# A change to a kernel

A Trainium2 kernel in raw Bass. Each change is traced through the code before it is run; then its result is given, and at the end why.

## The inputs

From the reference program:

~~~python
D_MODEL = 1024
BATCH = 1
SEQ = 256
DEPTH = 2
DEC_BATCH = 8
DEC_SEQ = 4
PAST_LEN = 2048
PAGE_SIZE = 128
MIX_A = D_MODEL // 2
SSM_GROUP = 16
NG_A = MIX_A // SSM_GROUP
SSM_STATE = 64
MIX_B = D_MODEL - MIX_A
HD_B = 64
NH_B = MIX_B // HD_B
CHUNK = 128
MIX_WIDTH = MIX_A + MIX_B
IN_WIDTH = MIX_A + 2 * MIX_B
D_FF = ((8 * D_MODEL // 3 + 63) // 64) * 64
N_EXPERTS = 8
TOP_K = 2
D_FF_EXPERT = D_FF // 2
N_DENSE = (DEPTH + 1) // 2
N_MOE = DEPTH // 2
EPS = 1e-6
DT_MIN = 1e-3
DT_MAX = 1e-1
kernel_name = "hybrid_s5_gmlp_decoder_step"
~~~

The reference program's inputs, by name, type and shape:

~~~text
x_prompt: float32 [1, 256, 1024]
x_sample: float32 [8, 4, 1024]
state_ssm_re: float32 [2, 8, 32, 64]
state_ssm_im: float32 [2, 8, 32, 64]
norm_mix: float32 [2, 1024]
w_in: float32 [2, 1024, 1536]
ssm_a_re: float32 [2, 32, 64]
ssm_a_im: float32 [2, 32, 64]
ssm_log_dt: float32 [2, 32]
ssm_b_re: float32 [2, 32, 64, 16]
ssm_b_im: float32 [2, 32, 64, 16]
ssm_c_re: float32 [2, 32, 16, 64]
ssm_c_im: float32 [2, 32, 16, 64]
ssm_d: float32 [2, 32, 16]
glu_w: float32 [2, 32, 16, 32]
glu_b: float32 [2, 32, 32]
sgu_w: float32 [2, 8, 128, 128]
sgu_b: float32 [2, 8, 128]
sgu_ln_g: float32 [2, 8, 64]
sgu_ln_b: float32 [2, 8, 64]
out_norm_a: float32 [2, 512]
out_norm_b: float32 [2, 512]
w_out: float32 [2, 1024, 1024]
norm_ffn: float32 [2, 1024]
ffn_w_gate: float32 [1, 1024, 2752]
ffn_w_up: float32 [1, 1024, 2752]
ffn_w_down: float32 [1, 2752, 1024]
router_w: float32 [1, 1024, 8]
router_b: float32 [1, 8]
moe_w_gate: float32 [1, 8, 1024, 1376]
moe_w_up: float32 [1, 8, 1024, 1376]
moe_w_down: float32 [1, 8, 1376, 1024]
norm_final: float32 [1024]
~~~

## The kernel

This version passes the check below. Parts that the changes do not touch are left out, as marked.

~~~python
from contextlib import ExitStack
import numpy as np
import concourse.bass as bass
from concourse import mybir
F32 = mybir.dt.float32
F32R = mybir.dt.float32r
I32 = mybir.dt.int32
U32 = mybir.dt.uint32
ALU = mybir.AluOpType
ACT = mybir.ActivationFunctionType
AX = mybir.AxisListType
P = 128
DEPTH = 2
DM = 1024
KT = DM // P
BS, LS = 8, 4
NSAMP = BS * LS
NPROMPT = 256
T = NSAMP + NPROMPT
# ... lines 20 to 23 left out
TILES = [(0, NSAMP), (NSAMP, P), (NSAMP + P, P)]
MIX = DM // 2
MT = MIX // P
IN_W = 3 * MIX
NG, GH, NST = 32, 16, 64
NP = NG // 2
# ... lines 30 to 32 left out
FT = 11
NE = 8
# ... lines 35 to 37 left out
MAXPASS = 3
# ... lines 39 to 51 left out
NCOL = _at
X_OUT = [0, 24]
# ... lines 54 to 63 left out
SLOT = 2 * FF
LEAD = KT
# ... lines 66 to 78 left out
def moe_by_pool(n):
    return n in POOL_LEAD if n < LEAD else (n - LEAD) % PER in POOL_STEPS
# ... lines 81 to 83 left out
def step_of(n, last=None):
# ... lines 85 to 89 left out
def bc(ap, n):
    return ap.unsqueeze(2).to_broadcast([ap.shape[0], ap.shape[1], n])
def rows(kk):
    return P if kk < FT - 1 else FF - P * (FT - 1)
def build(nc, x_d, consts_d, cols_d, misc_d, w_in_d, w_out_d, b_d, c_d, glu_d, ln_d, wst_d, wss_d,
# ... lines 95 to 97 left out
    with ctx:
        def sb(name, n, dt=F32):
            return ctx.enter_context(nc.sbuf_tensor(name, [P, n], dt))
        def sem(name):
            return ctx.enter_context(nc.semaphore(name))
# ... lines 103 to 108 left out
        G = sb("G", KT * IN_W)
# ... lines 110 to 114 left out
        _, wraw_d = over(("gap_raw", 8512, F32), ("wraw_d", SLOT, F32))
        hgb, _, wrnd_d = over(("hgb", 2 * KT * P, F32R), ("gap_rnd", 8512 - 2 * KT * P, F32), ("wrnd_d", SLOT, F32R))
        D = sb("D", FT * DM)
        Md, = over(("Md", 2 * FT * T + KT * T, F32R))
        Me, = over(("Me", 10016, F32R))
        M = sb("M", 11584)
# ... lines 121 to 124 left out
        cols = sb("cols", DEPTH * NCOL + 8)
# ... lines 126 to 132 left out
        eps = sb("eps", 1)
        ni_sb = sb("ni_sb", 1, I32)
        x = xb[:, :].rearrange("p (k t) -> p k t", t=T)
        h = hb[:, :].rearrange("p (k t) -> p k t", t=T)
        ident = consts[:, 0:P]
        upper = consts[:, P:2 * P]
        strict = consts[:, 2 * P:3 * P]
        iota = consts[:, 3 * P:4 * P]
        ones = consts[:, 4 * P:5 * P]
        rw = misc[:, 0:64].rearrange("p (k e) -> p k e", e=NE)
        rb = misc[:, 64:72]
        sbr = M[0:1, 10272:11328].rearrange("p (h t) -> p h t", h=NH)
        wssv = M[0:NSAMP, 11328:11584].rearrange("p (h t) -> p h t", h=NH)
        def col(l, name, i=0, n=1):
            return cols[:, l * NCOL + COLS[name][0] + i:l * NCOL + COLS[name][0] + i + n]
        w_in = G[:, :].rearrange("p (k f) -> p k f", f=IN_W)
        w_out = D[:, 0:KT * DM].rearrange("p (k f) -> p k f", f=DM)
# ... lines 150 to 175 left out
        Kt = M[:, 0:2048].rearrange("p (q s f) -> p q s f", q=MT, s=CH)
        rot = M[:, 2048:4096].rearrange("p (r n c) -> p r n c", r=2, n=NP)
        S = M[:, 4096:6432].rearrange("p (r n c) -> p r n c", r=2, n=NP)
        ua = M[:, 6432:7584].rearrange("p (q t) -> p q t", q=MT)
        ub = M[:, 7584:8736].rearrange("p (q t) -> p q t", q=MT)
        v = M[:, 8736:10272].rearrange("p (t f) -> p t f", t=3)
        sq2 = M[:, 0:KT * T].rearrange("p (k t) -> p k t", t=T)
        hid_h = Md[:, 0:FT * T].rearrange("p (m t) -> p m t", t=T)
# ... lines 184 to 189 stand in the diff
        het_l = Me[:, 7552:8960].rearrange("p (k s) -> p k s", k=FT)
        ye_h, ye_l = Me[:, 6144:7168], Me[:, 7552:8576]
        oh = Me[:, 8960:9728].rearrange("p (t s) -> p t s", t=3)
        sgt = Me[:, 9728:10016]
        he = M[:, 10016:11392]
        gslot = M[:, 11392:11393]
# ... lines 196 to 213 left out
        def dense_chunk(n):
# ... lines 215 to 220 left out
            return "down", kk, 0, rows(kk), DM
        def extent(step):
            return (rows(step[1]), DM) if step[0] == "down" else (P, FF)
        small = G[:, 11008:11168]
        lg = small[:, 0:24].rearrange("p (t e) -> p t e", t=3)
        m8 = small[:, 24:48].rearrange("p (t e) -> p t e", t=3)
        ixf = small[:, 48:72].rearrange("p (t e) -> p t e", t=3)
        mask = small[:, 72:96].rearrange("p (t e) -> p t e", t=3)
        gts = small[:, 96:120].rearrange("p (t e) -> p t e", t=3)
        e1 = small[:, 120:123]
        w0 = small[:, 123:126]
# ... lines 232 to 237 stand in the diff
        pos = postab[:, :].rearrange("p (t i) -> p t i", t=3)
        gat = gatetab[:, :].rearrange("p (t i) -> p t i", t=3)
# ... lines 240 to 245 stand in the diff
        mix_in = sem("mix_in")
        w_in_in = [sem(f"w_in_in{j}") for j in range(PIECES)]
        w_out_in = [sem(f"w_out_in{j}") for j in range(PIECES)]
        raw_in = [sem(f"raw_in{j}") for j in range(NRAW)]
        out_done = sem("out_done")
# ... lines 251 to 261 left out
        sq_ready = sem("sq_ready")
        ms_mm = sem("ms_mm")
        sd_ready = sem("sd_ready")
        h_ready = sem("h_ready")
        xadd = sem("xadd")
# ... lines 267 to 301 left out
        hh_ready = sem("hh_ready")
        hl_ready = sem("hl_ready")
        gu_mm = sem("gu_mm")
        silu_ready = sem("silu_ready")
        hid_ready = sem("hid_ready")
# ... lines 307 to 313 stand in the diff
        d_ready = sem("d_ready")
        e_ready = sem("e_ready")
        mask_ready = sem("mask_ready")
        pos_mm = sem("pos_mm")
        ni_ready = sem("ni_ready")
# ... lines 319 to 337 left out
        dve_chain = sem("dve_chain")
# ... lines 339 to 355 left out
        def _(sp):
            sp.dma_start(x, x_d).then_inc(x_in, 16)
            sp.dma_start(consts[:, :], consts_d).then_inc(const_in, 16)
            sp.dma_start(cols[:, :], cols_d).then_inc(const_in, 16)
            sp.dma_start(misc[:, :], misc_d).then_inc(const_in, 16)
            def load_in(l):
                src = w_in_d[l].rearrange("(k p) f -> p k f", p=P)
                for j, (k0, k1, f) in enumerate([(0, 4, 0), (4, KT, 0), (0, KT, 2 * MIX), (0, KT, MIX)]):
                    sp.dma_start(w_in[:, k0:k1, f:f + MIX], src[:, k0:k1, f:f + MIX]).then_inc(w_in_in[j], 16)
            def load_out(l):
                src = w_out_d[l].rearrange("(k p) f -> p k f", p=P)
                for j in range(PIECES):
                    sp.dma_start(w_out[:, 2 * j:2 * j + 2, :], src[:, 2 * j:2 * j + 2, :]).then_inc(w_out_in[j], 16)
            def raw_free(n):
                wait_low(sp, n - NRAW)
            load_in(0)
            for l in range(DEPTH):
                sp.wait_ge(bt_mm, 8 * (l + 1))
                sp.wait_ge(k_mm, l + 1)
                sp.wait_ge(cp_ready, l + 1)
                sp.wait_ge(rot_ready, l + 1)
                sp.wait_ge(st_ready, 4 * (l + 1))
                load_out(l)
                sp.wait_ge(ub_mm, 4 * (l + 1))
                if l == 0:
                    for n in range(DENSE):
# ... lines 382 to 385 left out
                        if kind == "down":
                            src = ffn_d_d[0, f0 + a * P:f0 + a * P + r, :]
                            dst = raw_slot(n)[0:r, 0:w]
                        else:
                            f0 += 2 * P * a
                            src = (ffn_g_d if kind == "gate" else ffn_u_d)[0].rearrange("(k p) f -> p k f", p=P)
                            if a < MPAIRS:
                                src = src[:, 4 * kh:4 * kh + 4, f0:f0 + 2 * P]
                                dst = raw_slot(n)[:, 0:w].rearrange("p (k f) -> p k f", k=4)
                            else:
                                src = src[:, :, f0:f0 + rows(FT - 1)]
                                dst = raw_slot(n)[:, 0:w].rearrange("p (k f) -> p k f", k=KT)
                        sp.dma_start(dst, src).then_inc(raw_in[n % NRAW], 16)
                    sp.wait_ge(chunk_used, DENSE)
                    load_in(1)
            def load_expert_chunk(e, row, step, n, i=None):
                kind, k = step
                r, w = extent(step)
                src = down_rows[bass.ds(row + k * P, r), :] if kind == "down" else (
                    moe_g_d if kind == "gate" else moe_u_d)[e, k * P:k * P + r, :]
                if n >= NSLOT:
                    sp.wait_ge(w_used, upto(i, 2 * PER, n - NSLOT + 1))
                sp.dma_start(raw_half(n)[0:r, 0:w], src).then_inc(w_in_slot[n % NSLOT], 16)
            for n in range(4):
                load_expert_chunk(0, 0, step_of(n), n)
            sp.wait_ge(y_mm, 4 * DEPTH)
            for n in range(4, 8):
                load_expert_chunk(0, 0, step_of(n), n)
            sp.wait_ge(glu_mm, 4 * DEPTH)
            load_expert_chunk(0, 0, step_of(8), 8)
            sp.wait_ge(ni_ready, 1)
            more = sp.value_load(ni_sb[0:1, 0:1], min_val=NE // 2 - 1, max_val=MAXPASS * NE // 2 - 1)
            def load_pair(i, last):
                experts = [(i * 2 + e) % NE for e in range(2 if last else 3)]
                rows_at = [sp.snap(experts[e] * FF) for e in range(2)]
                for n in range(NSLOT, NSLOT + 2 * PER - (PER - len(LAST_STEPS) + 1 if last else 0)):
                    step = step_of(n, LEAD + PER if last else None)
                    e = (n - LEAD) // PER + (step[0] == "gate")
                    load_expert_chunk(experts[e], rows_at[e % 2], step, n, i)
            with sp.Fori(0, more) as i:
# ... lines 426 to 432 stand in the diff
        def _(pool):
            n_chain = [0]
            def link(ins):
                n_chain[0] += 1
                ins.then_inc(pool_chain, 1)
                pool.wait_ge(pool_chain, n_chain[0])
            def low(n):
# ... lines 440 to 442 left out
                pool.tensor_tensor(lo[0:r, 0:w], raw_slot(n)[0:r, 0:w], hi[0:r, 0:w].bitcast(F32),
                                   ALU.subtract).then_inc(lo_pool, 1)
            def moe_low(n, i=None, last=None):
                r, w = extent(step_of(n, last))
                hi, lo = halves(n)
                pool.wait_ge(w_hi, upto(i, 2 * PER, n + 1))
                pool.tensor_tensor(lo[0:r, 0:w], raw_half(n)[0:r, 0:w], hi[0:r, 0:w].bitcast(F32),
                                   ALU.subtract).then_inc(w_lo_pool, 1)
            for l in range(DEPTH):
# ... lines 452 to 459 left out
                pool.dma_start(M[0:NSAMP, 11328:11584], wss_d[l]).then_inc(mix_in, 16)
                pool.dma_start(M[0:1, 10272:11328], sbias_d[l:l + 1, :]).then_inc(mix_in, 16)
                for r in range(2):
                    pool.dma_start(S[:, r, :, 0:NCS], h0_d[l, :, r]).then_inc(mix_in, 16)
                pool.memset(M[:, 0:2048], 0.0).then_inc(set_ready, 1)
# ... lines 465 to 514 left out
                pool.dma_start(vn_d[l], v[0:NSAMP, 0, :]).then_inc(vn_out, 16)
# ... lines 516 to 521 left out
            pool.wait_ge(fin_out, 32 * DEPTH)
            pool.wait_ge(vn_out, 16 * DEPTH)
# ... lines 524 to 526 left out
            pool.wait_ge(ni_ready, 1)
# ... lines 528 to 536 left out
        def _(act):
            def squares(src, dst, k0, wait):
                for k in range(src.shape[1]):
                    wait(k)
                    act.activation(dst[:, k0 + k, :], src[:, k, :], ACT.Square).then_inc(sq_ready, 1)
            def root(n, b, width, slot):
                act.wait_ge(ms_mm, n + 1)
                act.activation(rs[:, slot * T:(slot + 1) * T], bank(b), ACT.Sqrt, bias=eps[:, 0:1],
                               scale=1.0 / width).then_inc(sd_ready, 1)
            def high(n):
# ... lines 547 to 550 left out
                act.activation(split_slot(n)[0][0:r, 0:w], raw_slot(n)[0:r, 0:w], ACT.Copy).then_inc(hi_done, 1)
            def moe_high(n, i=None, last=None):
                r, w = extent(step_of(n, last))
                act.wait_ge(w_in_slot[n % NSLOT], upto(i, 16 * (2 * PER // NSLOT), 16 * (n // NSLOT + 1)))
                act.activation(halves(n)[0][0:r, 0:w], raw_half(n)[0:r, 0:w], ACT.Copy).then_inc(w_hi, 1)
            def hidden_act(hf, p):
# ... lines 557 to 562 left out
                act.activation(buf, ps[0:r, 4 * (p % 2):4 * (p % 2) + nb, 0:T], ACT.Silu).then_inc(silu_ready, 1)
                act.wait_ge(hid_ready, n + 1)
                act.activation(hid_h[0:r, 2 * p:2 * p + nb, :], buf, ACT.Copy).then_inc(hidh_ready, 1)
            act.wait_ge(dve_chain, 1)
            for l in range(DEPTH):
# ... lines 568 to 570 left out
                else:
                    squares(x, h, 0, lambda k: act.wait_ge(xadd, X_DENSE[1] + k + 1))
# ... lines 573 to 576 left out
                act.activation(sv(0), col(l, "log_dt", 0, 16), ACT.Exp).then_inc(dt_ready, 1)
                act.wait_ge(th_ready, l + 1)
                act.activation(sv(3), sv(1), ACT.Exp)
                act.activation(sv(4), sv(1), ACT.Exp, scale=float(CH)).then_inc(mag_ready, 1)
# ... lines 581 to 583 left out
                for q in range(MT):
                    act.wait_ge(ua_mm, 4 * l + q + 1)
                    act.activation(ua[:, q, :], bank(q), ACT.Copy).then_inc(ua_ready, 1)
# ... lines 587 to 596 left out
                for t, (_, n) in enumerate(TILES):
                    act.wait_ge(v_mm, 3 * l + t + 1)
                    act.activation(v[0:n, t, :], ps[0:n, t, :], ACT.Gelu_apprx_tanh).then_inc(v_ready, 1)
                for n in range(2 * MT):
                    r, q = divmod(n, MT)
                    act.wait_ge(bt_mm, 8 * l + n + 1)
                    act.activation(BT[:, r, 4 * q:4 * q + 4, :],
                                   ps[:, n % 4, :].rearrange("p (n s) -> p n s", n=4),
                                   ACT.Copy).then_inc(bt_ready, 1)
# ... lines 606 to 611 left out
                for q in range(MT):
                    act.wait_ge(ub_mm, 4 * l + q + 1)
                    act.activation(ub[:, q, :], bank(q), ACT.Gelu_apprx_tanh).then_inc(ub_ready, 1)
                for q in range(MT):
                    act.wait_ge(y_mm, 4 * l + q + 1)
                    act.activation(ua[:, q, :], bank((q + 1) % 4), ACT.Gelu_apprx_tanh).then_inc(y_ready, 1)
                for q in range(MT):
# ... lines 619 to 621 left out
                    act.activation(sg[:, (q % 2) * T:(q % 2 + 1) * T], bank(2 if q % 2 == 0 else 0),
                                   ACT.Tanh, bias=hb2[:, 4 * l + q:4 * l + q + 1],
                                   scale=0.5).then_inc(th2_ready, 1)
                squares(ub, h, MT, lambda k: act.wait_ge(yb_ready, 4 * l + k + 1))
                squares(ua, h, 0, lambda k: act.wait_ge(ya_ready, 4 * l + k + 1))
                root(4 * l + 1, 4, MIX, 1)
                root(4 * l + 2, 5, MIX, 0)
                if l == 0:
                    high(0)
# ... lines 631 to 639 stand in the diff
                    act.wait_ge(wo_mm, 8)
                    for n in range(5, DENSE + NSPLIT):
                        if n >= NSPLIT:
                            hf, c = divmod(n - NSPLIT, HALF_CHUNKS)
                            if c < 4 * MPAIRS and c % 4 == 3:
                                hidden_act(hf, c // 4)
                            elif c == 4 * MPAIRS + 1:
# ... lines 647 to 660 stand in the diff
                return ps[:, (4, 3, 5, 4)[r], :].rearrange("p (k s) -> p k s", s=2 * P)
            for r in range(4):
                act.wait_ge(gather_mm, r + 1)
                both = ps[:, 3 + r, :].rearrange("p (k s) -> p k s", s=2 * P)
                act.activation(hg_h[0][:, 2 * r:2 * r + 2, :], both[:, :, 0:P], ACT.Copy)
                act.activation(hg_h[1][:, 2 * r:2 * r + 2, :], both[:, :, P:2 * P], ACT.Copy).then_inc(hgh_ready, 1)
            for n in range(LEAD, LEAD + ACT_AHEAD):
                moe_high(n)
            act.wait_ge(ni_ready, 1)
            more = act.value_load(ni_sb[0:1, 0:1], min_val=NE // 2 - 1, max_val=MAXPASS * NE // 2 - 1)
            def one(i, a, last, final):
                n0, steps, end = expert(a, last)
                d0 = steps.index(("down", 0))
                ends = LEAD + PER if final else None
                for q in range(len(steps)):
                    if q == 0:
                        act.wait_ge(w_used, upto(i, 2 * PER, n0))
                        for b, (f0, f1) in enumerate(FCH):
                            act.activation(he[:, f0:f1], ps[:, b, 0:f1 - f0], ACT.Silu).then_inc(esilu_ready, 1)
                    if q == KT and a == 1 and not last:
                        act.wait_ge(w_used, upto(i, 2 * PER, n0 + KT))
                        act.activation(hg_h[1], stage, ACT.Copy).then_inc(hgbh_ready, 1)
# ... lines 683 to 692 left out
                    if a == 0 and not final and q - d0 in (5, 6, 9, 10):
                        r = (5, 6, 9, 10).index(q - d0)
                        act.wait_ge(gather_mm, i * 4 + 4 + r + 1)
                        act.activation(stage[:, 2 * r:2 * r + 2, :], gathered(r)[:, :, P:2 * P], ACT.Copy)
                        act.activation(hg_h[0][:, 2 * r:2 * r + 2, :], gathered(r)[:, :, 0:P], ACT.Copy).then_inc(hgh_ready, 1)
                    if q == d0 + FT:
                        output_act(i, a, n0 + q)
                    if (n := n0 + q + ACT_AHEAD) < (ends + len(LAST_STEPS) if final else n + 1):
                        moe_high(n, i, ends)
                if last:
                    output_act(i, a, n0 + len(steps))
            def output_act(i, a, used):
                act.wait_ge(w_used, upto(i, 2 * PER, used))
                act.wait_ge(sgt_ready, each(i, a, 1, 1))
                for b in range(2):
                    act.activation(ye_h[:, 512 * b:512 * b + 512], ps[:, 6 + b, :], ACT.Copy,
                                   scale=gslot).then_inc(yeh_ready, 1)
            with act.Fori(0, more) as i:
                for a in range(2):
                    one(i, a, False, False)
            for a in range(2):
# ... lines 714 to 720 stand in the diff
                for k in range(n):
                    pe.wait_ge(sq_ready, need + k + 1)
                    mm = pe.matmul(bank(b), ones, src[:, k0 + k, :], start=(k == 0), stop=(k == n - 1))
                mm.then_inc(ms_mm, 1)
            def split_mm(out, w_hi, w_lo, x_hi, x_lo, start, stop):
# ... lines 726 to 729 left out
            for l in range(DEPTH):
                mean_sum(h, 0, KT, 0, 24 * l)
                for q in range(MT):
                    for k in range(KT):
                        if q == 0:
                            pe.wait_ge(h_ready, 24 * l + k + 1)
                            pe.wait_ge(w_in_in[k // 4], 16 * (l + 1))
                        mm = pe.matmul(bank(q), w_in[:, k, q * P:(q + 1) * P], h[:, k, :],
# ... lines 738 to 788 left out
                for ft in range(MT):
                    for hh in range(2):
# ... lines 791 to 800 left out
                        for t in range(1, 3):
                            t0 = TILES[t][0]
# ... lines 803 to 806 left out
                for q in range(MT):
# ... lines 808 to 812 left out
                    for s in range(CH):
                        pe.matmul(yv[:, :, s:CH], Kt[:, q, s, :], uv[:, :, 0:CH - s],
                                  start=(s == 0), stop=False, skip_group_check=True)
                    for r in range(2):
                        for j in range(CH):
                            for pp in range(4):
                                n = 4 * q + pp
                                mm = pe.matmul(yv[32 * pp:32 * pp + 32, :, j], CPX[:, r, n, j + 1, :],
                                               S[:, r, n, 0:NCH], start=False,
                                               stop=(r == 1), skip_group_check=True)
                    mm.then_inc(y_mm, 1)
                for q in range(MT):
                    pe.wait_ge(y_ready, 4 * (l + 1))
                    if q >= 2:
                        pe.wait_ge(ya_ready, 4 * l + q - 1)
                    for z in range(2):
                        b = [1, 2][z] if q % 2 == 0 else [3, 0][z]
                        mm = pe.matmul(bank(b), glu[:, q, z, :], ua[:, q, :], start=True, stop=True)
                    mm.then_inc(glu_mm, 1)
# ... lines 832 to 849 stand in the diff
                            if p >= 2:
                                pe.wait_ge(hid_ready, (MPAIRS + 1) * hf + p - 1)
                            elif hf:
                                pe.wait_ge(xadd, X_DENSE[0] + 4 * (p + 1))
                            nb, r, nk = (2, P, 4) if p < MPAIRS else (1, rows(FT - 1), KT)
                            for z in range(2):
                                for k0 in range(0, KT, nk):
# ... lines 857 to 859 left out
                                    for m in range(nb):
                                        for k in range(nk):
                                            if n == 0 and m == 0 or n == 1 and m == 0:
                                                pe.wait_ge(hl_ready, k0 + k + 1)
                                            f = slice(m * P, m * P + r)
                                            mm = split_mm(ps[0:r, 4 * (p % 2) + 2 * z + m, 0:T],
# ... lines 866 to 870 left out
                        for kk in range(FT):
# ... lines 872 to 875 left out
                            for m in range(KT):
                                if kk == 0 and m % 4 == 0:
                                    pe.wait_ge(hid_ready, (MPAIRS + 1) * hf + MPAIRS + m // 4)
                                f = slice(m * P, (m + 1) * P)
                                mm = split_mm(bank(m), w_hi[0:r, f], w_lo[0:r, f], hid_h[0:r, kk, :],
                                              hid_l[0:r, kk, :], kk == 0, kk == FT - 1)
                                if kk == FT - 1 and m < KT - 1:
# ... lines 883 to 900 stand in the diff
                    lhs = strict[0:w, 0:n] if u == t else ones[0:w, 0:n]
                    pe.matmul(ps[0:n, 7, 8 * t:8 * t + 8], lhs, mask[0:w, u, :], start=(u == 0), stop=(u == t))
            for u, (_, w) in enumerate(TILES):
                mm = pe.matmul(ps[:, 7, 24:32], ones[0:w, :], mask[0:w, u, :], start=(u == 0), stop=(u == 2))
            mm.then_inc(pos_mm, 1)
            pe.wait_ge(tokl_ready, 6)
            def gather(r, b):
                for k in (2 * r, 2 * r + 1):
                    for t in (1, 2, 0):
                        n = TILES[t][1]
                        for z, part in enumerate((tok_h, tok_l)):
                            mm = pe.matmul(bank(b, 2 * P, (k % 2) * 2 * P), part[0:n, t, k * P:(k + 1) * P],
                                           oh[0:n, t, :], start=(t == 1 and z == 0), stop=(t == 0 and z == 1))
                mm.then_inc(gather_mm, 1)
            def gate_or_up(n, i, hg, k, b0):
                wait_halves(pe, n, i)
                w_hi, w_lo = halves(n)
                for b, (f0, f1) in enumerate(FCH):
                    o = ps[:, b0 + b, 0:f1 - f0]
# ... lines 920 to 927 left out
            def scatter(k, i, a, gathers):
# ... lines 929 to 935 left out
                elif k >= 5:
                    pe.wait_ge(xadd, each(i, a, 8, X_MOE + k - 1))
# ... lines 938 to 940 left out
                pe.matmul(bank(b), ye_l[:, f], sgt, start=False, stop=True).then_inc(sc_mm, 1)
# ... lines 942 to 948 left out
            pe.wait_ge(ni_ready, 1)
            more = pe.value_load(ni_sb[0:1, 0:1], min_val=NE // 2 - 1, max_val=MAXPASS * NE // 2 - 1)
            def one(i, a, last, final):
                n0, steps, _ = expert(a, last)
                gathers = a == 0 and not final
                for q, (kind, k) in enumerate(steps):
                    if q == 0:
                        pe.wait_ge(xadd, each(i, a, 8, X_MOE - 8 + 3))
# ... lines 957 to 974 left out
                    if kind == "down":
                        if k == 0:
                            pe.wait_ge(xadd, each(i, a, 8, X_MOE))
# ... lines 978 to 991 left out
                        if k == 1:
                            pe.wait_ge(goh_ready, each(i, a, 1, 1))
                            for t in (1, 2, 0):
                                t0, n = TILES[t]
# ... lines 996 to 1019 left out
        def _(dve):
            n_chain = [0]
            def link(ins):
                n_chain[0] += 1
                ins.then_inc(dve_chain, 1)
                dve.wait_ge(dve_chain, n_chain[0])
            def tt(o, a, b, op):
                return dve.tensor_tensor(o, a, b, op)
            def normalise(n, slot, pairs):
                dve.wait_ge(sd_ready, n)
                r = rs[:, slot * T:(slot + 1) * T]
                link(dve.reciprocal(r, r))
                for dst, src, gain in pairs:
                    dve.scalar_tensor_tensor(dst, src, gain, r, ALU.mult, ALU.mult).then_inc(h_ready, 1)
            def add_to_x(k, b):
                tt(x[:, k, :], x[:, k, :], bank(b), ALU.add).then_inc(xadd, 1)
            def low(n):
# ... lines 1037 to 1039 left out
                tt(lo[0:r, 0:w], raw_slot(n)[0:r, 0:w], hi[0:r, 0:w].bitcast(F32), ALU.subtract).then_inc(lo_dve, 1)
            def moe_low(n, i=None, last=None):
                r, w = extent(step_of(n, last))
                hi, lo = halves(n)
                dve.wait_ge(w_hi, upto(i, 2 * PER, n + 1))
                tt(lo[0:r, 0:w], raw_half(n)[0:r, 0:w], hi[0:r, 0:w].bitcast(F32), ALU.subtract).then_inc(w_lo_dve, 1)
            def hidden_dve(hf, p):
# ... lines 1047 to 1051 left out
                tt(buf, buf, ps[0:r, b0:b0 + nb, 0:T], ALU.mult).then_inc(hid_ready, 1)
                dve.wait_ge(hidh_ready, n + 1)
                tt(hid_l[0:r, 2 * p:2 * p + nb, :], buf, hid_h[0:r, 2 * p:2 * p + nb, :].bitcast(F32),
                   ALU.subtract).then_inc(hidl_ready, 1)
# ... lines 1056 to 1059 left out
            for l in range(DEPTH):
# ... lines 1061 to 1073 left out
                dve.tensor_scalar(sv(6), sv(6), TWO_PI / 4, None, ALU.add).then_inc(ang_ready, 1)
# ... lines 1075 to 1144 left out
                for t, (_, n) in enumerate(TILES):
# ... lines 1146 to 1148 left out
                    tt(v[0:n, t, :], v[0:n, t, :], lnb[0:n, :], ALU.add).then_inc(vn_ready, 1)
# ... lines 1150 to 1167 left out
                for q in range(MT):
# ... lines 1169 to 1191 left out
                    tt(oi, oi, v4(tmp), ALU.add).then_inc(st_ready, 1)
# ... lines 1193 to 1206 left out
                for ft in range(MT):
                    dve.wait_ge(sgu_mm, 4 * l + ft + 1)
                    dve.wait_ge(ub_ready, 4 * l + ft + 1)
                    tt(ub[:, ft, :], ub[:, ft, :], bank(4 + ft), ALU.mult).then_inc(yb_ready, 1)
                for q in range(MT):
                    dve.wait_ge(th2_ready, 4 * l + q + 1)
                    s_ = sg[:, (q % 2) * T:(q % 2 + 1) * T]
                    link(dve.tensor_scalar(s_, s_, 0.5, 0.5, ALU.mult, ALU.add))
                    dve.scalar_tensor_tensor(ua[:, q, :], bank(1 if q % 2 == 0 else 3), col(l, "glu_b1", q), s_,
                                             ALU.add, ALU.mult).then_inc(ya_ready, 1)
                dve.wait_ge(ya_ready, 4 * (l + 1))
                dve.wait_ge(yb_ready, 4 * (l + 1))
                for slot, n in ((1, 2), (0, 3)):
                    dve.wait_ge(sd_ready, 4 * l + n)
                    last = dve.reciprocal(rs[:, slot * T:(slot + 1) * T], rs[:, slot * T:(slot + 1) * T])
                link(last)
                for k in range(KT):
                    src, gain = (ua, "out_norm_a") if k < MT else (ub, "out_norm_b")
                    slot = 0 if k < MT else 1
                    dve.scalar_tensor_tensor(h[:, k, :], src[:, k % MT, :], col(l, gain, k % MT),
                                             rs[:, slot * T:(slot + 1) * T],
                                             ALU.mult, ALU.mult).then_inc(h_ready, 1)
# ... lines 1229 to 1239 stand in the diff
                        tt(h_l[:, k, :], h[:, k, :], h_h[:, k, :].bitcast(F32), ALU.subtract).then_inc(hl_ready, 1)
                    for n in range(5, DENSE + NSPLIT):
                        if n >= NSPLIT:
                            hf, c = divmod(n - NSPLIT, HALF_CHUNKS)
                            if c < 4 * MPAIRS and c % 4 == 3:
# ... lines 1245 to 1247 left out
                            elif c == HALF_CHUNKS - 1:
                                for m in range(KT):
                                    if m < KT - 1:
                                        dve.wait_ge(dn_mm, (KT - 1) * hf + m + 1)
                                    else:
                                        dve.wait_ge(chunk_used, HALF_CHUNKS * (hf + 1))
                                    dve.wait_ge(xadd, X_DENSE[0] + 8 * hf)
                                    add_to_x(m, m)
# ... lines 1256 to 1321 stand in the diff
                        last = dve.tensor_scalar(oh[0:n, t, a * P:(a + 1) * P], iota[0:n, :],
                                                 pos[0:n, t, bass.ds(i + a, 1)], None, ALU.is_equal)
                last.then_inc(oh_ready, 1)
            def gated_one_hots(i):
                for t, (_, n) in enumerate(TILES):
                    last = dve.tensor_scalar(goh[0:n, t, :], iota[0:n, :], pos[0:n, t, bass.ds(i, 1)],
                                             gat[0:n, t, bass.ds(i, 1)], ALU.is_equal, ALU.mult)
                last.then_inc(goh_ready, 1)
            def output_dve(i, a):
                for b in range(2):
                    f = slice(512 * b, 512 * b + 512)
                    dve.wait_ge(yeh_ready, each(i, a, 2, b + 1))
                    dve.scalar_tensor_tensor(ye_l[:, f], ps[:, 6 + b, :], gslot, ye_h[:, f].bitcast(F32),
                                             ALU.mult, ALU.subtract).then_inc(yel_ready, 1)
            def add_scattered(k, i, a):
                dve.wait_ge(sc_mm, each(i, a, 8, k + 1))
# ... lines 1338 to 1343 stand in the diff
                dve.wait_ge(hgh_ready, r + 1)
                tt(hg_l[0][:, k, :], both[:, :, 0:P], hg_h[0][:, k, :].bitcast(F32), ALU.subtract).then_inc(hgl_ready, 1)
                last = tt(hg_l[1][:, k, :], both[:, :, P:2 * P], hg_h[1][:, k, :].bitcast(F32), ALU.subtract)
            last.then_inc(hgbl_ready, 1)
            for n in range(LEAD, LEAD + LOW_AHEAD):
                if not moe_by_pool(n):
                    moe_low(n)
            dve.wait_ge(ni_ready, 1)
            more = dve.value_load(ni_sb[0:1, 0:1], min_val=NE // 2 - 1, max_val=MAXPASS * NE // 2 - 1)
            def one(i, a, last, final):
                n0, steps, _ = expert(a, last)
                d0 = steps.index(("down", 0))
                gathers = a == 0 and not final
                ends = LEAD + PER if final else None
                for q in range(len(steps)):
# ... lines 1359 to 1363 left out
                    if q == KT:
                        for b, (f0, f1) in enumerate(FCH):
# ... lines 1366 to 1370 left out
                            tt(he[:, f0:f1], he[:, f0:f1], ps[:, 3 + b, 0:f1 - f0], ALU.mult).then_inc(he_ready, 1)
                    if q == KT + 1 and a == 1 and not last:
                        dve.wait_ge(hgbh_ready, i + 1)
                        tt(hg_l[1], stage, hg_h[1].bitcast(F32), ALU.subtract).then_inc(hgbl_ready, 1)
# ... lines 1375 to 1386 left out
                    if q == d0 + 2:
                        dve.wait_ge(gtr_mm, each(i, a, 1, 1))
                        dve.tensor_reduce(gslot, bank(3), AX.X, ALU.add)
                        dve.tensor_scalar(sgt, bank(3), 0.0, None, ALU.is_gt).then_inc(sgt_ready, 1)
                    if gathers and q - d0 in (5, 6, 9, 10):
                        r = (5, 6, 9, 10).index(q - d0)
                        k = slice(2 * r, 2 * r + 2)
                        both = ps[:, (4, 3, 5, 4)[r], :].rearrange("p (k s) -> p k s", s=2 * P)
                        dve.wait_ge(hgh_ready, i * 4 + 4 + r + 1)
                        tt(hg_l[0][:, k, :], both[:, :, 0:P], hg_h[0][:, k, :].bitcast(F32),
                           ALU.subtract).then_inc(hgl_ready, 1)
# ... lines 1398 to 1403 left out
                    if not moe_by_pool(n) and (not final or n < ends + len(LAST_STEPS)):
                        moe_low(n, i, ends)
# ... lines 1406 to 1408 left out
                    add_scattered(m, i, a)
            with dve.Fori(0, more) as i:
                for a in range(2):
                    one(i, a, False, False)
# ... lines 1413 to 1419 stand in the diff
def _pair_blocks(a):
    out = np.zeros((P, NP, 2 * GH), np.float32)
    for g in range(2):
        out[g * NST:(g + 1) * NST, :, g * GH:(g + 1) * GH] = a[g::2].transpose(1, 0, 2)
# ... lines 1424 to 1426 left out
def kernel(**inputs):
# ... lines 1428 to 1431 left out
    tokens = np.concatenate([w["x_sample"].reshape(NSAMP, DM), w["x_prompt"].reshape(NPROMPT, DM)])
    d = {}
    d["x"] = tokens.T.reshape(KT, P, T).transpose(1, 0, 2)
# ... lines 1435 to 1438 left out
    cols = []
# ... lines 1440 to 1491 left out
    sp = np.asarray(res["out_sp"]).reshape(DEPTH, 2, NST, 2, NP)
    ss = np.asarray(res["out_ss"]).reshape(DEPTH, 2, NST, 2, NP, BS)
    sp = sp.transpose(3, 0, 4, 1, 2).reshape(2, DEPTH, 1, NG, NST)
# ... lines 1495 to 1499 left out
~~~

## The check

Each version is built for the chip and then run in the instruction-level simulator with its race detector on. The run must end, and the outputs must be finite and agree with the reference within bounds. A version can fail by a data race, a semaphore race, a deadlock, NaN or inf, wrong values, a read of memory that it has not written, or a refusal by the build. The simulator fills memory that was never written with NaN and refuses most reads of bytes that still belong to an earlier tile.

## Change 1, to the kernel above

~~~diff
--- before.py
+++ after.py
@@ -184,6 +184,7 @@
         hid_l = Md[:, FT * T:2 * FT * T].rearrange("p (m t) -> p m t", t=T)
         h_h = Md[:, 2 * FT * T:].rearrange("p (k t) -> p k t", t=T)
         h_l = hbr[:, :].rearrange("p (k t) -> p k t", t=T)
+        xg = M[:, 6144:6144 + KT * T].rearrange("p (k t) -> p k t", t=T)
         tok_h = Me[:, 0:3072].rearrange("p (t f) -> p t f", t=3)
         tok_l = Me[:, 3072:6144].rearrange("p (t f) -> p t f", t=3)
         het_h = Me[:, 6144:7552].rearrange("p (k s) -> p k s", k=FT)
@@ -232,6 +233,11 @@
         w1 = small[:, 126:129]
         cn = small[:, 129:132]
         r8 = small[:, 136:160].rearrange("p (t e) -> p t e", t=3)
+        first = G[:, 11352:11376].rearrange("p (t e) -> p t e", t=3)
+        place = G[:, 11376:11400].rearrange("p (t e) -> p t e", t=3)
+        rms = G[:, 11400:11403]
+        inv = G[:, 11404:11407]
+        warm = G[:, 11408:11409]
         ixv = G[:, 11168:11192].bitcast(U32).rearrange("p (t e) -> p t e", t=3)
         postab = G[:, 11192:11192 + 3 * TAB]
         gatetab = G[:, 11272:11272 + 3 * TAB]
@@ -240,6 +246,9 @@
         ps = ctx.enter_context(nc.psum_tensor("ps", [P, 8, 512], F32))
         def bank(b, n=T, at=0):
             return ps[:, b, at:at + n]
+        def tok_bank(n):
+            t, half = divmod(n, 2)
+            return ps[0:TILES[t][1], (2, 1, 3, 4, 5, 6)[n], :], slice(half * 512, half * 512 + 512)
         x_in = sem("x_in")
         const_in = sem("const_in")
         prep_in = sem("prep_in")
@@ -307,7 +316,10 @@
         hidh_ready = sem("hidh_ready")
         hidl_ready = sem("hidl_ready")
         dn_mm = sem("dn_mm")
+        xg_ready = sem("xg_ready")
         lg_mm = sem("lg_mm")
+        rms_ready = sem("rms_ready")
+        inv_ready = sem("inv_ready")
         htok_mm = sem("htok_mm")
         tokh_ready = sem("tokh_ready")
         tokl_ready = sem("tokl_ready")
@@ -426,7 +438,7 @@
                 load_pair(i, False)
             load_pair(more, True)
             for k in range(KT):
-                sp.wait_ge(h_ready, 48 + k + 1)
+                sp.wait_ge(h_ready, 40 + k + 1)
                 sp.dma_start(y_d[:, k, :], h[:, k, :]).then_inc(out_done, 16)
             sp.wait_ge(out_done, 16 * KT)
         @block.gpsimd
@@ -631,9 +643,16 @@
                     act.wait_ge(y_mm, 4)
                     for n in range(1, 5):
                         high(n)
-                squares(x, sq2, 0, lambda k: act.wait_ge(xadd, X_OUT[l] + k + 1))
-                root(4 * l + 3, 6, DM, 0)
+                if l:
+                    for n in range(4):
+                        moe_high(n)
+                for k in range(KT):
+                    act.wait_ge(xadd, X_OUT[l] + k + 1)
+                    act.activation(sq2[:, k, :], x[:, k, :], ACT.Square).then_inc(sq_ready, 1)
+                    if l and k < 4:
+                        moe_high(k + 4)
                 if l == 0:
+                    root(3, 6, DM, 0)
                     for k in range(KT):
                         act.wait_ge(h_ready, 16 + k + 1)
                         act.activation(h_h[:, k, :], h[:, k, :], ACT.Copy).then_inc(hh_ready, 1)
@@ -647,14 +666,15 @@
                                 hidden_act(hf, MPAIRS)
                         if n < DENSE:
                             high(n)
-            for n in range(LEAD):
-                moe_high(n)
+            act.wait_ge(lg_mm, 1)
+            act.activation(rms, ps[:, 7, 24:27], ACT.Sqrt, bias=eps[:, 0:1], scale=1.0 / DM).then_inc(rms_ready, 1)
+            act.activation(warm, eps[:, 0:1], ACT.Exp)
             act.wait_ge(vn_out, 32)
+            act.wait_ge(inv_ready, 1)
             for n in range(6):
-                t = n // 2
-                act.wait_ge(htok_mm, n + 1)
-                act.activation(tok_h[0:TILES[t][1], t, (n % 2) * 512:(n % 2 + 1) * 512],
-                               ps[0:TILES[t][1], n + 1, :], ACT.Copy).then_inc(tokh_ready, 1)
+                src, f = tok_bank(n)
+                t, w = n // 2, TILES[n // 2][1]
+                act.activation(tok_h[0:w, t, f], src, ACT.Copy, scale=inv[0:w, t:t + 1]).then_inc(tokh_ready, 1)
             act.wait_ge(d_ready, 1)
             act.activation(e1, cn, ACT.Exp).then_inc(e_ready, 1)
             def gathered(r):
@@ -714,7 +734,7 @@
                 one(more, a, a == 1, True)
             act.wait_ge(xadd, 16 * more + (X_MOE + 16))
             squares(x, h, 0, lambda k: None)
-            root(8, 0, DM, 0)
+            root(7, 0, DM, 0)
         @block.tensor
         def _(pe):
             def mean_sum(src, k0, n, b, need):
@@ -832,18 +852,37 @@
                 pe.wait_ge(yb_ready, 4 * (l + 1))
                 mean_sum(h, MT, MT, 4, 24 * l + 8)
                 mean_sum(h, 0, MT, 5, 24 * l + 12)
+                def route(k):
+                    pe.wait_ge(xg_ready, k + 1)
+                    pe.wait_ge(sq_ready, 24 * l + 16 + k + 1)
+                    for t in range(3) if k < 4 else (1, 2):
+                        out, _ = tok_bank(2 * t + k // 4)
+                        t0, n = TILES[t]
+                        pe.transpose(out[:, (k % 4) * P:(k % 4 + 1) * P], xg[:, k, t0:t0 + n], ident)
+                    for t in (1, 0, 2):
+                        t0 = TILES[t][0] if t else 0
+                        pe.matmul(ps[:, 7, 8 * t:8 * t + 8], xg[:, k, t0:t0 + P], rw[:, k, :],
+                                  start=(k == 0 and t == 1), stop=(k == KT - 1), skip_group_check=True)
+                    for t in range(3):
+                        t0 = TILES[t][0] if t else 0
+                        mm = pe.matmul(ps[:, 7, 24 + t:25 + t], sq2[:, k, t0:t0 + P], ones[:, 0:1],
+                                       start=False, stop=(k == KT - 1), skip_group_check=True)
+                    return mm
+                banks = 2 if l else 4
                 for m in range(KT):
-                    if m >= 4:
-                        pe.wait_ge(xadd, X_OUT[l] + m - 3)
+                    if m >= banks:
+                        pe.wait_ge(xadd, X_OUT[l] + m - banks + 1)
                     for k in range(KT):
                         if m == 0:
                             pe.wait_ge(h_ready, 24 * l + 8 + k + 1)
                             pe.wait_ge(w_out_in[k // 2], 16 * (l + 1))
-                        mm = pe.matmul(bank(m % 4), w_out[:, k, m * P:(m + 1) * P], h[:, k, :],
+                        mm = pe.matmul(bank(m % banks), w_out[:, k, m * P:(m + 1) * P], h[:, k, :],
                                        start=(k == 0), stop=(k == KT - 1))
                     mm.then_inc(wo_mm, 1)
-                mean_sum(sq2, 0, KT, 6, 24 * l + 16)
+                    if l and m:
+                        route(m - 1)
                 if l == 0:
+                    mean_sum(sq2, 0, KT, 6, 16)
                     for hf in range(2):
                         n = HALF_CHUNKS * hf
                         for p in range(MPAIRS + 1):
@@ -883,18 +922,11 @@
                                     mm.then_inc(dn_mm, 1)
                             mm.then_inc(chunk_used, 1)
                             n += 1
-            pe.wait_ge(h_ready, 48)
-            for t, (t0, n) in enumerate(TILES):
-                for k in range(KT):
-                    mm = pe.matmul(ps[0:n, 0, 8 * t:8 * t + 8], h[:, k, t0:t0 + n], rw[:, k, :],
-                                   start=(k == 0), stop=(k == KT - 1))
-            mm.then_inc(lg_mm, 1)
-            for n in range(6):
-                t0, w = TILES[n // 2]
-                for k in range(4):
-                    mm = pe.transpose(ps[0:w, n + 1, k * P:(k + 1) * P], h[:, 4 * (n % 2) + k, t0:t0 + w], ident)
-                mm.then_inc(htok_mm, 1)
-            pe.wait_ge(mask_ready, 3)
+            pe.wait_ge(xg_ready, KT)
+            for k in range(4, KT):
+                pe.transpose(tok_bank(1)[0][:, (k % 4) * P:(k % 4 + 1) * P], xg[:, k, 0:NSAMP], ident)
+            route(KT - 1).then_inc(lg_mm, 1)
+            pe.wait_ge(mask_ready, 1)
             for t, (t0, n) in enumerate(TILES):
                 for u in range(t + 1):
                     w = TILES[u][1]
@@ -1229,11 +1261,23 @@
                 for n in range(0 if l else 5):
                     if not by_pool(n):
                         low(n)
+                if l:
+                    for ap in (small[:, :], postab[:, :], gatetab[:, :]):
+                        last = dve.memset(ap, 0.0)
+                    link(last)
+                    lows = [n for n in range(LEAD) if not moe_by_pool(n)]
                 for m in range(KT):
                     dve.wait_ge(wo_mm, 8 * l + m + 1)
-                    add_to_x(m, m % 4)
-                dve.wait_ge(xadd, X_OUT[l] + 8)
-                normalise(4 * l + 4, 0, [(h[:, k, :], x[:, k, :], col(l, "norm_ffn", k)) for k in range(KT)])
+                    add_to_x(m, m % (2 if l else 4))
+                    if l:
+                        dve.wait_ge(xadd, X_OUT[1] + m + 1)
+                        dve.tensor_scalar(xg[:, m, :], x[:, m, :], col(1, "norm_ffn", m), None,
+                                          ALU.mult).then_inc(xg_ready, 1)
+                        if m < len(lows):
+                            moe_low(lows[m])
+                if l == 0:
+                    dve.wait_ge(xadd, X_OUT[0] + 8)
+                    normalise(4, 0, [(h[:, k, :], x[:, k, :], col(0, "norm_ffn", k)) for k in range(KT)])
                 if l == 0:
                     for k in range(KT):
                         dve.wait_ge(hh_ready, k + 1)
@@ -1256,66 +1300,35 @@
                         if n < DENSE and not by_pool(n):
                             low(n)
                     dve.wait_ge(xadd, X_DENSE[1] + 8)
-            for ap in (small[:, :], postab[:, :], gatetab[:, :]):
-                last = dve.memset(ap, 0.0)
-            link(last)
-            for n in range(LEAD):
-                if not moe_by_pool(n):
-                    moe_low(n)
-            dve.wait_ge(lg_mm, 1)
-            for t, (_, n) in enumerate(TILES):
-                last = tt(lg[0:n, t, :], ps[0:n, 0, 8 * t:8 * t + 8], rb[0:n, :], ALU.add)
-            link(last)
-            for t, (_, n) in enumerate(TILES):
-                last = dve.max(m8[0:n, t, :], lg[0:n, t, :])
-            link(last)
-            for t, (_, n) in enumerate(TILES):
-                dve.max_index(ixv[0:n, t, :], m8[0:n, t, :], lg[0:n, t, :])
-            tt(cn, m8[:, :, 1], m8[:, :, 0], ALU.subtract).then_inc(d_ready, 1)
-            dve.wait_ge(e_ready, 1)
-            dve.wait_ge(d_ready, 1)
-            link(dve.tensor_scalar(w0, e1, 1.0, None, ALU.add))
-            link(dve.reciprocal(w0, w0))
-            link(tt(w1, w0, e1, ALU.mult))
-            i8 = iota[:, 0:NE]
-            for t, (_, n) in enumerate(TILES):
-                last = dve.tensor_copy(ixf[0:n, t, 0:2], ixv[0:n, t, 0:2])
-            link(last)
-            for t, (_, n) in enumerate(TILES):
-                i0, i1 = ixf[0:n, t, 0:1], ixf[0:n, t, 1:2]
-                dve.tensor_scalar(mask[0:n, t, :], i8[0:n, :], i0, None, ALU.is_equal)
-                last = dve.tensor_scalar(r8[0:n, t, :], i8[0:n, :], i1, None, ALU.is_equal)
-            link(last)
-            for t, (_, n) in enumerate(TILES):
-                tt(mask[0:n, t, :], mask[0:n, t, :], r8[0:n, t, :], ALU.add).then_inc(mask_ready, 1)
-            for t, (_, n) in enumerate(TILES):
-                last = dve.tensor_scalar(gts[0:n, t, :], i8[0:n, :], ixf[0:n, t, 0:1], w0[0:n, t:t + 1],
-                                         ALU.is_equal, ALU.mult)
-            link(last)
-            for t, (_, n) in enumerate(TILES):
-                last = dve.scalar_tensor_tensor(gts[0:n, t, :], r8[0:n, t, :], w1[0:n, t:t + 1], gts[0:n, t, :],
+            dve.wait_ge(rms_ready, 1)
+            dve.reciprocal(inv, rms).then_inc(inv_ready, 1)
+            dve.wait_ge(inv_ready, 1)
+            for t in range(3):
+                last = dve.scalar_tensor_tensor(lg[:, t, :], ps[:, 7, 8 * t:8 * t + 8], inv[:, t:t + 1], rb,
                                                 ALU.mult, ALU.add)
             link(last)
+            for t in range(3):
+                last = dve.max(m8[:, t, :], lg[:, t, :])
+            link(last)
+            for t in range(3):
+                dve.max_index(ixv[:, t, :], m8[:, t, :], lg[:, t, :])
+            tt(cn, m8[:, :, 1], m8[:, :, 0], ALU.subtract).then_inc(d_ready, 1)
+            dve.wait_ge(d_ready, 1)
+            link(dve.tensor_copy(ixf[:, :, 0:2], ixv[:, :, 0:2]))
+            i8 = iota[:, 0:NE].unsqueeze(1).to_broadcast([P, 3, NE])
+            tt(first, i8, bc(ixf[:, :, 0], NE), ALU.is_equal)
+            link(tt(r8, i8, bc(ixf[:, :, 1], NE), ALU.is_equal))
+            tt(mask, first, r8, ALU.add).then_inc(mask_ready, 1)
+            dve.wait_ge(mask_ready, 1)
+            link(dve.tensor_scalar(place, mask, 1000.0, -1000.0, ALU.mult, ALU.add))
             for n in range(6):
-                t, f = n // 2, slice((n % 2) * 512, (n % 2 + 1) * 512)
-                w = TILES[t][1]
+                src, f = tok_bank(n)
+                t, w = n // 2, TILES[n // 2][1]
                 dve.wait_ge(tokh_ready, n + 1)
-                tt(tok_l[0:w, t, f], ps[0:w, n + 1, :], tok_h[0:w, t, f].bitcast(F32),
-                   ALU.subtract).then_inc(tokl_ready, 1)
-            dve.wait_ge(mask_ready, 3)
+                dve.scalar_tensor_tensor(tok_l[0:w, t, f], src, inv[0:w, t:t + 1], tok_h[0:w, t, f].bitcast(F32),
+                                         ALU.mult, ALU.subtract).then_inc(tokl_ready, 1)
             dve.wait_ge(pos_mm, 1)
-            link(dve.tensor_reduce(cn[:, 0:1], ps[:, 7, 24:32], AX.X, ALU.max))
-            dve.tensor_scalar(cn[:, 1:2], cn[:, 0:1], 128.0, 4.0, ALU.is_gt, ALU.mult)
-            link(dve.tensor_scalar(cn[:, 2:3], cn[:, 0:1], 256.0, 4.0, ALU.is_gt, ALU.mult))
-            link(tt(cn[:, 1:2], cn[:, 1:2], cn[:, 2:3], ALU.add))
-            dve.tensor_scalar(ni_sb[:, :], cn[:, 1:2], 3.0, None, ALU.add).then_inc(ni_ready, 1)
-            for t, (_, n) in enumerate(TILES):
-                link(dve.tensor_scalar(r8[0:n, t, :], mask[0:n, t, :], 1000.0, -1000.0, ALU.mult, ALU.add))
-                link(tt(r8[0:n, t, :], r8[0:n, t, :], ps[0:n, 7, 8 * t:8 * t + 8], ALU.add))
-                for r in range(MAXPASS):
-                    dve.tensor_scalar(pos[0:n, t, NE * r:NE * r + NE], r8[0:n, t, :], -128.0 * r, None, ALU.add)
-                    last = dve.tensor_copy(gat[0:n, t, NE * r:NE * r + NE], gts[0:n, t, :])
-            link(last)
+            link(tt(pos[:, :, 0:NE], place, ps[:, 7, 0:24].rearrange("p (t e) -> p t e", t=3), ALU.add))
             def one_hots(i):
                 for a in range(2):
                     for t, (_, n) in enumerate(TILES):
@@ -1338,6 +1351,23 @@
                 dve.wait_ge(xadd, each(i, a, 8, X_MOE - 8 + k + 1))
                 add_to_x(k, SCATTER_BANK[k])
             one_hots(0)
+            link(dve.tensor_reduce(cn[:, 0:1], ps[:, 7, 24:32], AX.X, ALU.max))
+            dve.tensor_scalar(cn[:, 1:2], cn[:, 0:1], 128.0, 4.0, ALU.is_gt, ALU.mult)
+            link(dve.tensor_scalar(cn[:, 2:3], cn[:, 0:1], 256.0, 4.0, ALU.is_gt, ALU.mult))
+            link(tt(cn[:, 1:2], cn[:, 1:2], cn[:, 2:3], ALU.add))
+            dve.tensor_scalar(ni_sb[:, :], cn[:, 1:2], 3.0, None, ALU.add).then_inc(ni_ready, 1)
+            for r in range(1, MAXPASS):
+                dve.tensor_scalar(pos[:, :, NE * r:NE * r + NE], pos[:, :, 0:NE], -128.0 * r, None, ALU.add)
+            dve.wait_ge(e_ready, 1)
+            link(dve.tensor_scalar(w0, e1, 1.0, None, ALU.add))
+            link(dve.reciprocal(w0, w0))
+            link(tt(w1, w0, e1, ALU.mult))
+            tt(gts, first, bc(w0, NE), ALU.mult)
+            link(tt(r8, r8, bc(w1, NE), ALU.mult))
+            link(tt(gts, gts, r8, ALU.add))
+            for r in range(MAXPASS):
+                last = dve.tensor_copy(gat[:, :, NE * r:NE * r + NE], gts)
+            link(last)
             for r in range(4):
                 both = ps[:, 3 + r, :].rearrange("p (k s) -> p k s", s=2 * P)
                 k = slice(2 * r, 2 * r + 2)
@@ -1413,7 +1443,7 @@
             for a in range(2):
                 one(more, a, a == 1, True)
             dve.wait_ge(xadd, 16 * more + (X_MOE + 16))
-            normalise(9, 0, [(h[:, k, :], x[:, k, :], cols[:, DEPTH * NCOL + k:DEPTH * NCOL + k + 1])
+            normalise(8, 0, [(h[:, k, :], x[:, k, :], cols[:, DEPTH * NCOL + k:DEPTH * NCOL + k + 1])
                              for k in range(KT)])
 def _by_feature(a, n):
     return a.reshape(n, P).T
~~~

### Trace

1. Hunks in order.
 - Views: `xg` = M[6144:8448]; `first`, `place`, `rms`, `inv`, `warm` in G[11352:11409].
 - `tok_bank`: banks 2, 1, 3, 4, 5, 6. New semaphores `xg_ready`, `rms_ready`, `inv_ready`.
 - SP: final `h_ready` base becomes 40.
 - ACT: in layer 1 `moe_high(0..7)` moves around the squares; root(7) is dropped there; `rms` and a warming Exp are added; `tok_h` is scaled by `inv`; the final root is 7.
 - PE: `route`, two output banks in layer 1, router sums in bank 7, `mask_ready` 1.
 - DVE: memsets and lows move earlier, `xg` is written, router arithmetic is batched, the count and gate arithmetic moves behind `one_hots(0)`; the final normalise is 8.

2. Counts. Layer 0 gives `ms_mm` 4 and layer 1 now gives 3, so the final sum is the eighth; root(7) waits for 8. `sd_ready` likewise reaches 8 for `normalise(8, ...)`. `h_ready` is 24 + 16 = 40 before the final eight, matching `40 + k + 1`. `sq_ready` still gains eight in layer 1, so `24 * l + 16 + k + 1` runs 41 to 48. These agree.

3. Does `xg` overwrite something live? M[6144:8448] covers the end of S, all of `ua`, and `ub` up to 8448; `v` starts at 8736. The first `xg` write follows `wo_mm` 9. PE issues that product after `h_ready`, whose DVE writes consumed `ua` and `ub`; ACT's squares of them preceded `sd_ready`, and the S products preceded `y_mm`. `sq2` ends at 2304, so it does not touch `xg`. `tok_h` later covers `sq2`, but waits through `inv_ready`, `rms_ready` and `lg_mm`. Any state DMA that reads S is in left-out lines. No printed conflict appears.

4. Output loop, layer 1, two banks. m=0 and m=1 use banks 0 and 1. m=2 waits `xadd` X_OUT+1, which is the add of m=0; m=7 waits X_OUT+6, the add of m=5, also bank 1. Route(0) runs after product 1 and waits `xg_ready` 1 and square 41. Its transposes write banks 2, 3 and 5; for k≥4 banks 4 and 6. Banks 4 and 5 held mean sums, already read by ACT before the `sd_ready` that leads to `h_ready`. Bank 1 gets `tok_bank(1)` only after `pe.wait_ge(xg_ready, KT)`, behind the last add. No collision remains.

5. Bank 7. The only start is `k == 0 and t == 1`, the first product there. The Trainium skill's PSUM page says such a product clears the whole bank over the quadrants written, and that later products without the flag overwrite where bits are clear and add where set. Columns 8:16, then 0:8, 16:24, then 24..26 therefore begin clean and accumulate over k=0..7. All outputs span 128 partitions, so `lg` and `rms` read written data. Earlier bank 7 contents (`sgu`) were read before `yb_ready`, which PE waited for.

6. The position products reuse bank 7 after `mask_ready` 1. DVE's `lg` reads finished before the mask, and ACT's `rms` read finished before `inv`. For t=0 only 32 rows are rewritten, while `pos` is added over 128 rows. Rows 32..127 keep finite logits, since `start` clears bits and not data, and `one_hots` reads only [0:n]. Stale but harmless.

7. Can moving the expert conversions deadlock? DVE's `moe_low(lows[m])` waits for ACT's high part. ACT issues 0..3 first, then k+4 after each square k. When DVE has done `xadd` m+1, ACT can reach chunk m+4 (up to 7). So `lows[m] <= m + 4` is enough, which holds if the pool takes at most four of eight; POOL_LEAD is left out. The places of `halves(n)` are also left out, so whether any overlaps `w_out` cannot be settled here.

8. DVE chain. `inv` waits on itself; `lg`, `max` and `ixf` are linked. `first` has no increment, but `r8` behind it is linked and the queue is FIFO in the printed use. `mask` is waited before `place`. Memset of small, `postab` and `gatetab` (G up to 11344 if TAB is 24) follows the `ub_ready` waits, hence the last reads of those `w_in` columns. The new names start at 11352.

9. Tokens. `tok_h` uses `scale=inv[0:w, t:t + 1]`, a per-partition scalar legal for ACT. `tok_l` computes src·inv − tok_h after `tokh_ready` n+1, so ACT and DVE are on different banks. The gather waits for `tokl_ready` 6 before rewriting banks 3 to 6.

10. Moved block and its waits. `cn` is written by `tt(cn, m8[:, :, 1], m8[:, :, 0], ALU.subtract).then_inc(d_ready, 1)`. ACT reads all three columns: `act.activation(e1, cn, ACT.Exp).then_inc(e_ready, 1)`. Before the change, `dve.wait_ge(e_ready, 1)` stood immediately after the difference, ahead of every later write of `cn`. Now the order on DVE is: `one_hots(0)`, `link(dve.tensor_reduce(cn[:, 0:1], ps[:, 7, 24:32], AX.X, ALU.max))`, writes of cn[:, 1:2] and cn[:, 2:3], `ni_ready`, `pos` copies, and only then `dve.wait_ge(e_ready, 1)`.

11. Does another wait order ACT's read before that reduce? DVE's last wait on ACT before it is `tokh_ready` n+1, at most 6. ACT issues the sixth `tok_h` copy, then `act.wait_ge(d_ready, 1)`, then the Exp. So `tokh_ready` 6 fires before the Exp, and says nothing about its completion. `pos_mm` comes from PE after `mask_ready` and depends on no ACT work after the `rms` read. The links wait on `dve_chain`, DVE's own. `one_hots` only increments `oh_ready`. `tokl_ready` goes from DVE to PE. `e_ready` is the Exp's own increment, and its wait is after the writes. Nothing orders the pair.

12. Consequence. Cells cn[:, 0:3] may be read by ACT while DVE puts the maximum count and thresholds there. On a usual schedule the Exp finishes first, because DVE still has a token subtraction, a position add and six one-hots to do, so values may be right. The overview page says engines have their own streams and synchronise only through semaphores; elapsed time is no order.

13. After it: `gts` and `gat` are linked before the gated one-hots, and `ps[:, 7, 24:32]` is read before `ni_ready`, which PE waits for before the loop. No further fault there.

14. Weighing. Counts, banks and accumulation close. The placement of halves stays unseen. The unordered `cn` write against ACT's `e1` read is plain in the printed lines on every schedule as a missing order, though its values may survive. Forecast: the race detector reports a data race on `cn`.

Verdict before the run: it fails with a data race (chance of passing: 12 in 100).

### Result

The version failed with a data race.

~~~text
RaceCondition: Single-core race (core 0)
WRITE(G) without proper synchronization with prior op READ(G) which is Activation instruction #282, but this WRITE is only synchronized with Activation instructions through #281.
Prior Instruction I-2101 : ACT Activation wait:S[d_ready]>=1 out=[dt.float32@G_set+11128:[[12288, 128], [1, 3]]] in=[dt.float32@G_set+11137:[[12288, 128], [1, 3]], 0, 1, 0] func=ActivationFunctionType.Exp  update:S[e_ready]++1
Current Instruction I-8112 : DVE TensorReduce out=[dt.float32@G_set+11137:[[12288, 128], [1, 1]]] in=[dt.float32@ps_set+3608:[[4096, 128], [1, 8]]] op=AluOpType.max axis=AxisListType.X  update:S[dve_chain]++1
~~~

## Trying a fix

Steps 10 and 11 found it: the READ is ACT's Exp (#282, I-2101) over `cn` at G+11137, the WRITE is DVE's `tensor_reduce` (I-8112), covered only through #281. Its `e_ready` wait must precede the reduce; placed after `one_hots(0)`, it keeps the reordering.

~~~diff
--- before.py
+++ after.py
@@ -1352,4 +1352,5 @@
                 add_to_x(k, SCATTER_BANK[k])
             one_hots(0)
+            dve.wait_ge(e_ready, 1)
             link(dve.tensor_reduce(cn[:, 0:1], ps[:, 7, 24:32], AX.X, ALU.max))
             dve.tensor_scalar(cn[:, 1:2], cn[:, 0:1], 128.0, 4.0, ALU.is_gt, ALU.mult)
@@ -1359,5 +1360,4 @@
             for r in range(1, MAXPASS):
                 dve.tensor_scalar(pos[:, :, NE * r:NE * r + NE], pos[:, :, 0:NE], -128.0 * r, None, ALU.add)
-            dve.wait_ge(e_ready, 1)
             link(dve.tensor_scalar(w0, e1, 1.0, None, ALU.add))
             link(dve.reciprocal(w0, w0))
~~~

`e_ready` completes with the Exp, so all writes of `cn` now follow its read, and `w0` still reads a finished `e1`. No deadlock is added: the Exp waits only for earlier ACT work and `d_ready`, which DVE has already given. No count changes. The remaining risk is a later fault that the stop at I-8112 hid, in the gate arithmetic or in left-out lines; the printed lines show none. Chance of passing: 86 in 100.

The patched version passed the check.

The pass confirms that the `e_ready` wait ahead of the reduce closes the race; the patched version was not run on a chip. This cures the fault. The count writes and the `pos` copies lose their overlap with the Exp. "all writes of `cn` now follow its read" is too wide: the difference that raises `d_ready` still precedes it. Nor "must" the wait move: separate cells for the count would also do.

## Why change 1 failed

The overview skill page gives the rule: engines run in parallel and synchronise only through semaphores. A write by one engine over bytes that another engine has yet to read therefore has to be ordered behind the completion of that read, by one wait or by a chain of waits. In the starting kernel `dve.wait_ge(e_ready, 1)` stood directly after the difference that fills `cn`, ahead of the count.

A chip could compute gate weights from overwritten values; no run shown tells how often.

The trace in hindsight. Steps 10 and 11 decided the case and hold. The recount of steps 2 and 4 agrees: eight sums, `h_ready` 40, squares 41 to 48, banks 2, 3, 5 and then 4, 6.

Step 3 left open any state DMA that reads `S`. Step 7 left open POOL_LEAD and the places of `halves(n)`. The patched version keeps all of those lines, so its pass settles these doubts for the simulator. It also keeps the bank 7 sums and the two-bank loop of steps 4 to 6, and the read before `ni_ready` of step 13.

To carry over. When a block that reuses a scratch tile is moved relative to a wait, check that the first overwrite is still ordered, by a wait or a chain of waits, behind the completion of the other engine's last earlier read of those bytes; a count raised by that engine's preceding instruction does not cover the read.
